# Hybrid SSD and short-convolution block with gated feed-forward network

A Trainium2 kernel in Tile, and a series of changes to it. Each change is traced through the code, then its result is given.

The kernel multiplies the normalised input by column blocks of `w_in`, most of them with a seven-product block scheme in `Pair`, and the rest as plain products in `direct_tile` and, for the step columns, in `steps_pe`. Each FP32 operand is split into a high and a low F32R part, and three TensorE matmuls per product add into one of the eight PSUM banks of tag "sm". Python generators in `side`, `aux` and `scans` weave the convolutions, the state scan and `norm` between matmuls, while ScalarE, VectorE and gpsimd evacuate, split and scale. The `ms` stream then forms the projections and `ffn_phase` the gated feed-forward part, with intermediates in DRAM tiles. The framework allots "pg" pages and banks at first write and derives every semaphore from the recorded reads and writes.

## The inputs

The reference program's inputs, by name, type and shape:

~~~text
x: float32 [1, 1024, 1024]
norm_mix_w: float32 [1, 1024]
w_in: float32 [1, 1024, 10272]
ssd_conv_w: float32 [1, 4, 3072]
ssd_conv_b: float32 [1, 3072]
dt_bias: float32 [1, 32]
a_log: float32 [1, 32]
d_skip: float32 [1, 32]
ssd_norm_w: float32 [1, 2048]
w_ssd_proj: float32 [1, 2048, 1024]
sconv_w: float32 [1, 3, 1024]
w_sconv_proj: float32 [1, 1024, 1024]
w_o: float32 [1, 1024, 1024]
norm_ffn_w: float32 [1, 1024]
w_gate: float32 [1, 1024, 2816]
w_up: float32 [1, 1024, 2816]
w_down: float32 [1, 2816, 1024]
final_norm_w: float32 [1024]
~~~

## The kernel

This version passes the check below. Parts that the changes do not touch are left out, as marked.

~~~python
from contextlib import ExitStack
import concourse.bass as bass
import concourse.tile as tile
from concourse import mybir
from concourse._compat import with_exitstack
from concourse.masks import make_identity, make_upper_triangular
F32 = mybir.dt.float32
F32R = mybir.dt.float32r
AF = mybir.ActivationFunctionType
ALU = mybir.AluOpType
P = 128
S = 1024
D = 1024
KT = D // P
NT = S // P
G = 4
HPG = 8
H = G * HPG
NS = 128
INNER = 2048
XBC0 = INNER
B0 = XBC0 + INNER
# ... lines 23 to 29 left out
FH = 2816
FT = FH // P
EPS = 1e-6
NPAGES = 47
@with_exitstack
def hybrid_block(ctx: ExitStack, tc: tile.TileContext, x, nmw, w_in, cw, cb, dtb, alog, dsk, snw,
                 wssd, scw, wsc, wo, nfw, wg, wu, wd, fnw, out):
    nc = tc.nc
    ET = mybir.EngineType
# ... lines 39 to 41 left out
    cp = ctx.enter_context(tc.tile_pool(name="cp", bufs=1))
    pp = ctx.enter_context(tc.tile_pool(name="pp", bufs=NPAGES))
    sp = ctx.enter_context(tc.tile_pool(name="sp", bufs=2))
    sm = ctx.enter_context(tc.tile_pool(name="sm", bufs=8, space=bass.MemoryType.PSUM))
    dr = ctx.enter_context(tc.tile_pool(name="dr", bufs=1, space=bass.MemoryType.DRAM))
    cnt = [0]
    def nm(s):
        cnt[0] += 1
        return f"{s}_{cnt[0]}"
    def page(s, shape=(P, 1024), dt=F32):
        return pp.tile(list(shape), dt, tag="pg", name=nm(s))
    def bank(s):
        return sm.tile([P, 512], F32, tag="sm", name=nm(s))
    HB = (P, 2, 512)
# ... lines 56 to 65 left out
    def mm3(o, lh, ll, rh, rl, first, last):
        nc.tensor.matmul(o, lh, rh, start=first, stop=False)
        nc.tensor.matmul(o, lh, rl, start=False, stop=False)
        nc.tensor.matmul(o, ll, rh, start=False, stop=last)
    ident = cp.tile([P, P], F32, name="ident")
    make_identity(nc, ident)
    caus = cp.tile([P, P], F32, name="caus")
    make_upper_triangular(nc, caus, val=1.0, diag=True)
    ones = cp.tile([P, 1], F32, name="ones")
    nc.vector.memset(ones, 1.0)
    epst = cp.tile([P, 1], F32, name="epst")
    nc.vector.memset(epst, EPS)
    def rstd_of(ssq, n, s):
        shp = list(ssq.shape)
        v = sp.tile(shp, F32, tag="rv", name=nm(s + "v"))
        nc.vector.tensor_scalar(v, ssq, 1.0 / n, EPS, op0=ALU.mult, op1=ALU.add)
        r = sp.tile(shp, F32, tag="rr", name=nm(s + "r"))
        nc.scalar.activation(r, v, AF.Sqrt)
        nc.vector.reciprocal(r, r)
        q = sp.tile(shp, F32, tag="rq", name=nm(s + "q"))
# ... lines 86 to 99 left out
    def rows_acc(src, s):
        return src, [], sp.tile([P, len(src)], F32, tag="ssq", name=nm(s + "ss"))
    def rows_sq(src, s, engs="aaaa"):
        acc = rows_acc(src, s)
        for e in engs:
            rows_sq_on(e, acc, s)
        return acc
    def rows_scale(src, xn, ssq, act=(), pool=()):
# ... lines 108 to 115 left out
        return xn
    def fill(rows, raw, half, wcol):
        for k in range(KT):
            if k % 2 == 0:
# ... lines 120 to 130 left out
    class Slab:
        def __init__(self, src, shape, s="w"):
            self.src, self.shape, self.s = src, shape, s
            self.st = self.hl = None
# ... lines 135 to 138 left out
        def split(self):
# ... lines 140 to 143 left out
            return self.hl
    def wslab(w, c0, cols=P, r0=0):
        return Slab(w[r0:r0 + D, c0:c0 + cols].rearrange("(k p) f -> p k f", p=P), (P, KT, cols))
    def wrows(w, r0, n, c0, cols):
        return Slab(w[r0:r0 + n * P, c0:c0 + cols].rearrange("(k p) f -> p k f", p=P), (P, n, cols))
    side = []
    def pump(n=1):
        for _ in range(n):
            while side:
                try:
                    next(side[0])
                    break
                except StopIteration:
                    side.pop(0)
    def drain():
        while side:
            pump()
    aux = []
    def pump_aux():
        while aux:
            try:
                next(aux[0])
                break
            except StopIteration:
                aux.pop(0)
    LD, LS = 3, 1
    def run(jobs):
        slabs = [j[0] for j in jobs]
        for i, (slab, pe, ev) in enumerate(jobs):
            slab.split()
            for k in range(i + 1, min(i + 1 + LS, len(slabs))):
                slabs[k].split()
            for k in range(i + 1, min(i + 1 + LD, len(slabs))):
                slabs[k].load()
            wh, wl = slab.hl
            slab.hl = None
            ev(pe(wh, wl))
            del wh, wl
    def every(gen):
        for _ in gen:
            pass
    xt = [page("x") for _ in range(NT)]
    wdt_s = sp.tile([P, KT * H], F32, tag="eb", name="wdts").rearrange("p (k h) -> p k h", h=H)
    warm = cp.tile([P, 1], F32, name="warm")
    nc.scalar.activation(warm, epst, AF.Sqrt)
    for i in range(4):
        nc.sync.dma_start(xt[i], x[i * P:(i + 1) * P, :])
    ra = cp.tile([96, P], F32, name="ra")
    nc.gpsimd.dma_start(ra, cw[0].rearrange("k (i p) -> (k i) p", p=P))
    rb = cp.tile([80, P], F32, name="rb")
    nc.gpsimd.dma_start(rb[0:8, :], nmw.rearrange("o (i p) -> (o i) p", p=P))
    nc.gpsimd.dma_start(rb[8:16, :], nfw.rearrange("o (i p) -> (o i) p", p=P))
    nc.gpsimd.dma_start(rb[16:40, :], cb.rearrange("o (i p) -> (o i) p", p=P))
    nc.gpsimd.dma_start(rb[40:56, :], snw.rearrange("o (i p) -> (o i) p", p=P))
    nc.gpsimd.dma_start(rb[56:80, :], scw[0].rearrange("k (i p) -> (k i) p", p=P))
    def more_loads():
        for i in range(4, NT):
            nc.sync.dma_start(xt[i], x[i * P:(i + 1) * P, :])
    d2 = cp.tile([16, 2], F32, name="d2")
    dtbc = cp.tile([H, 1], F32, name="dtbc")
    al = cp.tile([P, 1], F32, name="al")
    def small_loads():
        nc.gpsimd.dma_start(d2, dsk.rearrange("o (i j) -> (o i) j", j=2))
        nc.gpsimd.dma_start(dtbc, dtb.rearrange("o h -> h o"))
        for q in range(4):
            nc.gpsimd.dma_start(al[32 * q:32 * q + 32, :], alog.rearrange("o h -> h o"))
    rd = cp.tile([16, 2, 64], F32, name="rd")
    cols = cp.tile([P, 192], F32, name="cols")
    cwc = lambda k, i: cols[:, k * 24 + i:k * 24 + i + 1]
    nmc = cols[:, 96:104]
    nfc = cols[:, 104:112]
    cbc = lambda i: cols[:, 112 + i:113 + i]
    snc = lambda i: cols[:, 136 + i:137 + i]
    scc = lambda k, i: cols[:, 152 + k * 8 + i:153 + k * 8 + i]
    dkc = lambda i: cols[:, 176 + i:177 + i]
    ac_d = dr.tile([NT, H, P], F32, name="ac_d")
    e_d = dr.tile([NT, H, P], F32, name="e_d")
    xbc_g = [dr.tile([6 * P, S], F32, name=f"xbc_g{i}") for i in range(G)]
    z_g = [dr.tile([512, S], F32, name=f"z_g{i}") for i in range(G)]
    z_d = [z_g[i // 4][i % 4 * P:i % 4 * P + P, :] for i in range(16)]
    b12_d = dr.tile([2, P, 2, 512], F32, name="b12_d")
    y_g = [dr.tile([512, S], F32, name=f"y_g{i}") for i in range(G)]
    v_g = [dr.tile([512, S], F32, name=f"v_g{i}") for i in range(2)]
    xbc_d = [xbc_g[i // 4][(2 + i % 4) * P:(3 + i % 4) * P, :] for i in range(16)] + \
        [xbc_g[i % 4][i // 4 % 2 * P:i // 4 % 2 * P + P, :] for i in range(16, 24)]
    v_d = [v_g[i // 4][i % 4 * P:i % 4 * P + P, :] for i in range(KT)]
    ga_a, gb_a = dr.tile([D, S], F32, name="ga_a"), dr.tile([D, S], F32, name="gb_a")
    ga_d = [ga_a[i * P:i * P + P, :] for i in range(KT)]
    gb_d = [gb_a[i * P:i * P + P, :] for i in range(KT)]
    rs_d = [dr.tile([4, P], F32, name=f"rs_d{i}") for i in range(2 * G)]
    dtt = cp.tile([P, NT, H], F32, name="dtt")
    wdt = cp.tile([P, NT, H], F32, name="wdt")
    pac = cp.tile([P, NT, H], F32, name="pac")
    V = nc.vector
    def time_steps(ps):
        a = cp.tile([P, 1], F32, name="a")
        nc.scalar.activation(a, al, AF.Exp)
        V.tensor_scalar_mul(a, a, -1.0)
        t1, t2 = page("ts", (P, 4, 256)), page("ts", (P, 4, 256))
        u, e, r, q, ac = t1[:, 0], t1[:, 1], t1[:, 2], t1[:, 3], t2[:, 0]
        raw = page("tr", (H, S))
        for hf in range(2):
            nc.scalar.activation(raw[:, hf * 512:hf * 512 + 512], ps[hf][:H], AF.Identity, bias=dtbc)
        for i in range(4):
            nc.sync.dma_start(u[32 * i:32 * i + 32, :], raw[:, i * 256:i * 256 + 256])
        nc.gpsimd.memset(ac, 1.0)
        nc.gpsimd.memset(ac.rearrange("h (c l) -> h c l", l=P)[:, :, 0:1], 0.0)
        def rest():
            yield
            yield
# ... lines 254 to 298 left out
    halves, norms, kept = {}, [], {}
    def want(i, part):
        if i < 2 * G:
            g, o = i // 2, i % 2 * 512
# ... lines 303 to 317 left out
    def prep_eb(j):
        g, c = items[j]
        if c > 0:
            eb = bufs["e", j] = sp.tile([P, 4, P], F32, tag="eb", name=nm("eb"))
# ... lines 322 to 324 left out
    def prep2(j):
        g, c = items[j]
        ab = bufs[j]
        if 0 < c < NT - 1:
            bufs["c", j] = cd = sp.tile([P, HPG], F32, tag=f"cd{j % 2}", name=nm("cd"))
# ... lines 330 to 339 left out
    def part1(j):
# ... lines 341 to 365 left out
        if not last:
            bh = sp.tile([P, P], F32R, tag="bh", name=nm("bh"))
# ... lines 368 to 373 left out
        cbm = sp.tile([P, P], F32, tag="cbm", name=nm("cbm"))
        V.tensor_mul(cbm, pcb[:, 0:P], caus)
        if not last:
            bl = sp.tile([P, P], F32R, tag="bl", name=nm("bl"))
# ... lines 378 to 389 left out
    def part2(j):
# ... lines 391 to 397 left out
        if not last:
            ns = sp.tile([P, HPG * 64], F32, tag="st", name=nm("st"))
# ... lines 400 to 431 left out
    def norm(g, hf, y0, y1):
        ys, o = (y0, y1), slice(hf * 512, hf * 512 + 512)
        for i in range(2):
            z = page("z", HB)
# ... lines 436 to 440 left out
        for y, z in zip(ys, (zs, z)):
            nc.gpsimd.tensor_mul(y, y, z)
        yield
        yield
# ... lines 445 to 460 left out
        rst = sp.tile([4, P], F32, tag="rst", name=nm("rst"))
        nc.scalar.activation(rst, prt[:4, :P], AF.Copy)
        rd_ = rs_d[2 * g + hf]
        nc.sync.dma_start(rd_, rst)
        rbc = page("rbc", (P, 512))
# ... lines 466 to 469 left out
        for r in range(4):
            z = ys[r // 2][:, r % 2]
            V.scalar_tensor_tensor(z, z, snc(4 * g + r), rbc, op0=ALU.mult, op1=ALU.mult)
            if r % 2:
                yield
                if hf == 0 or r > 1:
                    nc.sync.dma_start(y_g[g][128 * (r - 1):128 * (r + 1), o].rearrange("(r p) l -> p r l", p=P),
                                      ys[r // 2])
        if hf == 0:
            kept[g] = ys
            return
        b11, b21 = kept.pop(g)
        b12, b22 = ys
        t1, t2 = page("s1", HB), page("s2", HB)
        for t, a, b, f in ((t1, b11, b12, "T1"), (t2, t1, b22, "T2"), (b12, b12, b22, "T3"), (b21, b21, t2, "T4")):
            V.tensor_add(t, a, b)
            nc.sync.dma_start(yt_d[f][256 * g:256 * g + 256, :].rearrange("(k p) f -> p k f", p=P), t)
            yield
    def scans():
        def step_norms():
            for n in list(norms):
                if next(n, 0) == 0:
                    norms.remove(n)
        def one(f, j):
            f(j)
            step_norms()
        want(0, 0)
        want(0, 2)
        prep(0)
        prep(1)
        prep_eb(1)
        yield
        prep2(0)
        for j in range(len(items)):
            one(part1, j)
            yield
            if j > 0:
                one(part2, j - 1)
                yield
        one(part2, len(items) - 1)
        yield
        while norms:
            step_norms()
            yield
    def conv_silu(i):
        def f(u):
            acc = page("cv")
            nc.scalar.activation(acc, u, AF.Identity, bias=cbc(i), scale=cwc(3, i))
            yield
            for sh in (1, 2, 3):
                V.scalar_tensor_tensor(acc[:, sh:], u[:, :S - sh], cwc(3 - sh, i), acc[:, sh:],
                                       op0=ALU.mult, op1=ALU.add)
                if sh < 3:
                    yield
            del u
            nc.scalar.activation(acc, acc, AF.Silu)
            nc.scalar.dma_start(xbc_d[i], acc)
            yield
        return f
    def silu_z(i):
        def f(u):
            nc.scalar.activation(u, u, AF.Silu)
            nc.scalar.dma_start(z_d[i], u)
            yield
        return f
    held = {}
    def conv_sc(j):
        def f(u):
            held[j] = u
            return
            yield
        return f
    def conv_sx(j):
        def f(u):
            sc = held[j]
            V.tensor_mul(sc, u, sc)
            yield
            v = held[j] = page("v")
            nc.scalar.activation(v, sc, AF.Copy, scale=scc(2, j))
            yield
            for sh in (1, 2):
                V.scalar_tensor_tensor(v[:, sh:], sc[:, :S - sh], scc(2 - sh, j), v[:, sh:],
                                       op0=ALU.mult, op1=ALU.add)
                yield
        return f
    def conv_sb(j):
        def f(u):
            v = held.pop(j)
            V.tensor_mul(v, u, v)
            nc.sync.dma_start(v_d[j], v)
            yield
            if j in (5, 7):
                aux.append(v_sums(j - 5))
        return f
    def gate_raw(dst):
        hold = []
        def f(ps, hf):
            if hf == 0:
                hold.append(page("gt"))
            nc.scalar.activation(hold[0][:, hf * 512:hf * 512 + 512], ps, AF.Copy)
            if hf:
                nc.scalar.dma_start(dst, hold.pop())
        return f
    NEG_A, NEG_B = (1, 3, 4, 5, 7), (1, 2, 4, 6, 7)
    A_OF = {1: "A11", 2: "A12", 3: "S4", 4: "A22", 5: "S1", 6: "S2", 7: "S3"}
    B_OF = {1: "B11", 2: "B21", 3: "B22", 4: "T4", 5: "T1", 6: "T2", 7: "T3"}
    ORDER = (1, 2, 6, 5, 7, 3, 4)
    def mmc(o, lh, ll, rh, rl, first, last):
        nc.tensor.matmul(o, lh, rh, start=first, stop=False, skip_group_check=True)
        nc.tensor.matmul(o, lh, rl, start=False, stop=False, skip_group_check=True)
        nc.tensor.matmul(o, ll, rh, start=False, stop=last, skip_group_check=True)
# ... lines 581 to 600 left out
    def flat(t):
        return t.rearrange("p a l -> p (a l)")
    def weight_forms(s, kind, kh):
        return {f"{kind}{i}": dr.tile([kh * P, 576], F32, name=f"{s}_d{i}")[:, 0:512] for i in range(1, 5)}
    FU = FT // 2
# ... lines 606 to 608 left out
    def yk(l, k):
        return k // 2 * 4 + 2 * l + k % 2
    def v_sums(k):
        return weight_sums("T", vt_d, [(v_g[0], k * P, v_g[1], k * P, k * P, 256)])
# ... lines 613 to 618 left out
    def blk(w, r, n, c):
        return lambda t: nc.sync.dma_start(
            t, w[r * P:(r + n) * P, c * 512:c * 512 + 512].rearrange("(k p) f -> p k f", p=P))
    def frm(d, f, k, n):
        return lambda t: nc.sync.dma_start(t, d[f][:, k:k + n, :])
    def wfrm(d, f, k, n):
        return lambda t: nc.sync.dma_start(t, d[f][k * P:(k + n) * P, :].rearrange("(k p) f -> p k f", p=P))
# ... lines 626 to 645 left out
        def bank(self, m):
            return self.g.chain["b" if self.n in (1, 6, 7, 4) else "d"][m]
        def pe(self, m):
            n, g = self.n, self.g
            if self.k == 0 and n == 1:
                g.chain.setdefault("b", []).append(bank("gb"))
            if self.k == 0 and n in (2, 5):
                if m == 0:
                    g.chain["d"] = []
                if m % 2 == 0:
                    g.chain["d"] += [bank("gd"), bank("gd")]
            o = self.bank(m)
            mo = slice(m * P, (m + 1) * P)
            (ah, al), (bh, bl) = self.ops
            for k in range(self.w):
                mmc(o, ah[:, k, mo], al[:, k, mo], bh[:, k, :], bl[:, k, :],
                    self.k + k == 0 and n in (1, 2, 5), self.k + k == g.kh - 1 and n in (2, 3, 4))
# ... lines 663 to 668 left out
        def __init__(self, *gemms):
            self.chunks = [c for g in gemms for c in g.chunks]
            self.at = self.ld = self.sp = 0
# ... lines 672 to 678 left out
        def step(self):
            c = self.chunks[self.at]
            self.at += 1
            self.ahead(self.at + 4, self.at + 2)
            if c.g.first is not None:
                c.g.first(c)
            for m in range(4):
                c.pe(m)
            if c.last:
                for m in range(4):
                    c.g.ev(c.n, m, c.bank(m))
            return c
    T = {}
    def put(name, pages):
        T[name] = []
        for pg in pages:
            T[name].append(split(pg, "t", HB))
            yield
    def half_b(name, k):
        h, l = T[name][k // 2]
        return h[:, k % 2, :], l[:, k % 2, :]
    class Pair:
# ... lines 701 to 715 left out
        def source(self, what):
            return {"A1": lambda: self.y.st, "S4": lambda: self.y.st, "S2": lambda: self.s2,
                    "S1": lambda: self.x.st[:, 0:4], "A2": lambda: self.x.st[:, 4:8]}[what]()
        def hi(self, what):
# ... lines 720 to 724 left out
            self.hl[what] = t
            nc.scalar.activation(t[0], self.source(what), AF.Copy)
        def lo(self, what):
            h, l = self.hl.pop(what)
# ... lines 729 to 734 left out
        def pe(self, n):
            ah, al = self.ops.pop(n)
            if n == 1:
                self.b = bank("pb")
            if n in (2, 5):
                self.d = bank("pd")
            o = self.b if n in (1, 6, 7, 4) else self.d
            for k in range(4):
                bh, bl = half_b(B_OF[n], k)
                mmc(o, ah[:, k], al[:, k], bh, bl, k == 0 and n in (1, 2, 5), k == 3 and n in (2, 3, 4))
        def ev(self, n):
            lo, hi = slice(0, 512), slice(512, 1024)
            if n == 1:
                self.u1 = page("u")
                nc.scalar.activation(self.u1[:, lo], self.b, AF.Copy)
            elif n == 2:
                V.tensor_add(self.u1[:, lo], self.u1[:, lo], self.d)
            elif n == 6:
                nc.scalar.activation(self.u1[:, hi], self.b, AF.Copy)
            elif n == 5:
                self.u2 = page("u")
                nc.scalar.activation(self.u2[:, hi], self.d, AF.Copy)
            elif n == 7:
                V.tensor_add(self.u2[:, hi], self.u2[:, hi], self.b)
            elif n == 3:
                V.tensor_add(self.u1[:, hi], self.u1[:, hi], self.d)
                side.append(self.done[0](self.u1))
                self.u1 = self.d = None
            else:
                nc.scalar.activation(self.u2[:, lo], self.b, AF.Copy)
                side.append(self.done[1](self.u2))
                self.u2 = self.b = None
    z_pairs = [Pair(i * P, (silu_z(i), silu_z(i + 1))) for i in range(0, 10, 2)]
    x_pairs = [Pair(XBC0 + i * P, (conv_silu(i), conv_silu(i + 1))) for g in range(G)
               for i in (4 * g, 4 * g + 2)]
    bc_pairs = [Pair(XBC0 + i * P, (conv_silu(i), conv_silu(i + 1))) for i in (16, 18, 20, 22)]
    sc_pairs = [Pair(c0 + j * P, (f(j), f(j + 1))) for j in (0, 2, 4, 6)
                for c0, f in ((SC0, conv_sc), (SX0, conv_sx), (SB0, conv_sb))]
    first = z_pairs[:3]
    rest_p = []
    conv_p = [bc_pairs[0], bc_pairs[2], x_pairs[0], x_pairs[1], x_pairs[2], x_pairs[3], bc_pairs[1], bc_pairs[3]] + \
        x_pairs[4:]
    free_p = sc_pairs + z_pairs[3:]
    while conv_p or free_p:
        if conv_p:
            rest_p.append(conv_p.pop(0))
        if free_p:
            rest_p.append(free_p.pop(0))
    pairs = first + rest_p
    NF = len(first)
    slots = [(p, n) for n in (1, 2, 5, 6, 7, 3, 4) for p in first] + \
        [(p, n) for p in rest_p for n in ORDER]
    STAGES = {1: ((2, "A1", 3), (0, "A1", 2)), 2: (), 6: ((1, "S3", 3), (1, "S2", 3), (2, "S2", 3), (0, "S2", 2)),
              5: ((1, "S1", 3), (2, "S1", 3), (0, "S1", 2)), 7: ((1, "S4", 3), (2, "S4", 3), (0, "S4", 2)), 3: (),
              4: ((2, "A2", 4), (0, "A2", 3))}
    when = {}
    for i, (p, n) in enumerate(slots):
        for stage, what, d in STAGES[n]:
            if p not in first or what not in ("S3", "A1"):
                when.setdefault(i - d, []).append((stage, i, p, what))
        if p in first and n == 5:
            when.setdefault(i - 4, []).append((1, i, p, "S3"))
    def make(i):
        for stage, _, p, what in sorted(when.pop(i, []), key=lambda e: e[:2]):
            (p.lo, p.sums, p.hi)[stage](what)
    loaded = [0]
    def load_pairs(n):
        while loaded[0] < min(n, len(pairs)):
            pairs[loaded[0]].y.load()
            pairs[loaded[0]].x.load()
            loaded[0] += 1
    def slot(i):
        p, n = slots[i]
        p.pe(n)
        p.ev(n)
    z_held = []
    def z_raw(i):
        def f(ps, hf):
            if hf == 0:
                z_held.append((i, page("gt")))
            nc.scalar.activation(z_held[-1][1][:, hf * 512:hf * 512 + 512], ps, AF.Copy)
            if hf and len(z_held) == 3:
                for k, t in z_held:
                    nc.scalar.activation(t, t, AF.Silu)
                    nc.scalar.dma_start(z_d[k], t)
                z_held.clear()
        return f
    direct = [(wslab(w_in, i * P), z_raw(i)) for i in range(10, 16)]
    for j in range(KT):
        direct += [(wslab(w_in, GA0 + j * P), gate_raw(ga_d[j])), (wslab(w_in, GB0 + j * P), gate_raw(gb_d[j]))]
    scan_steps = scans()
    turn, SCAN_STEPS = [0, 0], 2 * G * NT + 1
    def pump_scan(n=1):
        for _ in range(n):
            next(scan_steps, None)
    def direct_hi(slab):
        slab.load()
        slab.hl = page("wh", slab.shape, F32R), page("wl", slab.shape, F32R)
        nc.scalar.activation(slab.hl[0], slab.st, AF.Copy)
    def direct_lo(slab):
        V.tensor_sub(slab.hl[1], slab.st, slab.hl[0].bitcast(F32))
        slab.st = None
    def direct_tile(i):
        slab, ev = direct[i]
        wh, wl = slab.hl
        slab.hl = None
        for hf in range(2):
            ps = bank("pr")
            for k in range(KT):
                bh, bl = half_b(f"B{k // 4 + 1}{hf + 1}", k % 4)
                mm3(ps, wh[:, k, :], wl[:, k, :], bh, bl, k == 0, k == KT - 1)
                turn[0] += 1
                due = turn[0] * SCAN_STEPS // (len(direct) * 2 * KT - 4)
                if due > turn[1]:
                    turn[1] = due
                    pump_scan()
                if k % 8 == 5:
                    pump_aux()
                if i + 1 < len(direct) and (hf, k) == (0, 1):
                    direct_hi(direct[i + 1][0])
                if i + 1 < len(direct) and (hf, k) == (0, 7):
                    direct_lo(direct[i + 1][0])
                if i + 2 < len(direct) and (hf, k) == (0, 2):
                    direct[i + 2][0].load()
            ev(ps, hf)
    TO = {1: (0, 0), 2: (0, 0), 6: (0, 1), 5: (1, 1), 7: (1, 1), 3: (0, 1), 4: (1, 0)}
    class Merge:
        def __init__(self, gd, plus):
            self.gd, self.plus = gd, plus
            self.c, self.g = {}, {}
        def first(self, c):
# ... lines 866 to 869 left out
            if c.k == 0:
                self.g[i, j] = [page("gt", HB) for _ in range(2)]
                for m in range(2):
                    cols_of(self.gd[512 * i + 256 * m:512 * i + 256 * m + 256, :], j, 2)(self.g[i, j][m])
# ... lines 874 to 876 left out
        def ev(self, n, m, o):
            i, j = TO[n]
            if n in (1, 6, 5) and m == 0:
                self.c[i, j] = [page("mc", HB) for _ in range(2)]
            if n == 4:
                t = self.g[i, j][m // 2]
                V.scalar_tensor_tensor(t[:, m % 2, :], t[:, m % 2, :], -1.0, o, op0=ALU.mult, op1=ALU.mult)
                self.c[i, j] = self.g[i, j]
            else:
                t = self.c[i, j][m // 2][:, m % 2, :]
                if n in (1, 6, 5):
                    nc.scalar.activation(t, o, AF.Copy, scale=1.0 if i == j else -1.0)
                else:
                    (V.tensor_add if i == j else V.tensor_sub)(t, t, o)
            if m == 3 and n in (2, 7, 3, 4):
                side.append(self.gated(n, i, j))
        def gated(self, n, i, j):
# ... lines 894 to 925 left out
    my = Merge(ga_a, mv.c)
    def a_raw(w, at):
        return lambda f, k, n: blk(w, at(int(f[2]) - 1, k), n, int(f[1]) - 1)
    def fa_v(f, k, n):
        return wfrm(sc_d, f, k, n) if f[0] == "S" else a_raw(wsc, lambda l, k: 4 * l + k)(f, k, n)
    def fa_y(f, k, n):
        return wfrm(ss_d, f, k, n) if f[0] == "S" else a_raw(wssd, yk)(f, k, n)
    def cols_of(rows, j, n):
        return lambda t: nc.sync.dma_start(t, rows[:, j * 512:j * 512 + 512].rearrange("(k p) l -> p k l", p=P))
# ... lines 935 to 942 left out
    A_IN_C = {"A11": (0, 0), "A12": (1, 0), "A22": (1, 1)}
    def fa_o(f, k, n, now=False):
        return my.c[A_IN_C.get(f, f)][k // 2] if now else None
    def fb_o(f, k, n):
        return wfrm(wo_d, f, k, n) if f[0] == "T" else blk(wo, 4 * (int(f[1]) - 1) + k, n, int(f[2]) - 1)
    h1 = [None] * NT
    hn = [None] * NT
    sq1 = cp.tile([P, NT, 2], F32, name="sq1")
# ... lines 951 to 964 left out
    def h1_rows(half, act):
        ts = range(4 * half, 4 * half + 4)
        s = sp.tile([P, 4], F32, tag="ssq", name=nm("hss"))
# ... lines 968 to 977 left out
    h1_d = [dr.tile([P, D], F32, name=f"h1_d{i}") for i in range(NT)]
    u_d = [dr.tile([P, FU, 512], F32, name=f"u_d{i}") for i in range(7)]
    U_AT = {"A11": 0, "A12": 1, "A22": 2, "S1": 3, "S2": 4, "S3": 5, "S4": 6}
    def ffn_phase():
        T = {}
        nfn = cp.tile([P, KT], F32, name="nfn")
# ... lines 984 to 989 left out
        def wcol(half, k):
            return (nfn if half == k // 4 else nfc)[:, k:k + 1]
        raw0, raw1 = ([], []), ([], [])
        def first_half():
            rows0 = h1_rows(0, (2, 3))
            yield
            yield
            yield from fill(rows0, raw0, 0, wcol)
            yield from put("B11", raw0[0])
            yield from put("B21", raw0[1])
# ... lines 1000 to 1023 left out
        def unit(u):
            raw, opd, cur = {}, {}, {}
            MADE = {"A11": ("A11", None), "A12": ("A12", None), "A22": ("A22", None), "S1": ("A21", "A22"),
# ... lines 1027 to 1041 left out
            def prep(n):
                opd[n] = split(raw[A_OF[n]], "w", (P, 4, 2, P))
            def pe(n):
                h, l = opd.pop(n)
                if n == 1:
                    cur["b"] = [bank("fb") for _ in range(2)]
                if n in (2, 5):
                    cur["d"] = [bank("fd") for _ in range(2)]
                for m in range(2):
                    o = cur["b" if n in (1, 6, 7, 4) else "d"][m]
                    for k in range(4):
                        th, tl = T[B_OF[n]][k // 2]
                        mmc(o, h[:, k, m, :], l[:, k, m, :], th[:, k % 2, :], tl[:, k % 2, :],
                            k == 0 and n in (1, 2, 5), k == 3 and n in (2, 3, 4))
# ... lines 1056 to 1058 left out
            def ev(n):
                b, d = cur.get("b"), cur.get("d")
                if n == 1:
                    cur["c11"] = page("c", HB)
                    for m in range(2):
                        nc.scalar.activation(cur["c11"][:, m, :], b[m], AF.Copy, scale=-1.0)
                elif n == 2:
                    cur["ua"], cur["ub"] = page("ua", HB), page("ub", HB)
                    c = cur.pop("c11")
                    for m in range(2):
                        V.tensor_add(c[:, m, :], c[:, m, :], d[m])
                    gated(c, cur["ua"][:, 0, :])
                elif n == 6:
                    cur["c12"] = page("c", HB)
                    for m in range(2):
                        nc.scalar.activation(cur["c12"][:, m, :], b[m], AF.Copy, scale=-1.0)
                elif n == 5:
                    c = cur["c22"] = page("c", HB)
                    for m in range(2):
                        nc.scalar.activation(c[:, m, :], d[m], AF.Copy)
                elif n == 7:
                    c = cur.pop("c22")
                    for m in range(2):
                        V.tensor_add(c[:, m, :], c[:, m, :], b[m])
                    gated(c, cur["ub"][:, 0, :])
                elif n == 3:
                    c = cur.pop("c12")
                    for m in range(2):
                        V.tensor_sub(c[:, m, :], c[:, m, :], d[m])
                    gated(c, cur["ua"][:, 1, :])
                else:
                    g = page("sg", (P, 512))
                    nc.scalar.activation(g, b[0], AF.Silu)
                    V.tensor_mul(cur["ub"][:, 1, :], b[1], g)
                    ua, ub = cur["ua"], cur["ub"]
                    cur.clear()
                    def sums():
                        us, ut = page("us", HB), page("ut", HB)
                        a11, a21, a22, a12 = ua[:, 0, :], ua[:, 1, :], ub[:, 0, :], ub[:, 1, :]
                        s1, s2, s3, s4 = us[:, 0, :], us[:, 1, :], ut[:, 0, :], ut[:, 1, :]
                        V.tensor_sub(s1, a21, a22)
                        V.tensor_sub(s2, s1, a11)
                        yield
                        V.tensor_sub(s3, a11, a21)
                        V.tensor_add(s4, a12, s2)
                        yield
                        for name, t in (("A11", a11), ("A12", a12), ("A22", a22), ("S1", s1), ("S2", s2), ("S3", s3),
                                        ("S4", s4)):
                            nc.sync.dma_start(u_d[U_AT[name]][:, u, :], t)
                        yield
                    later.append(sums())
            return [(lambda n=n: prep(n), lambda n=n: pe(n), lambda n=n: ev(n)) for n in ORDER], load
        units = [unit(u) for u in range(FU)]
        steps = [s for st, _ in units for s in st]
        loads = [(u, f) for u in range(FU) for f in ("A11", "A12", "S1", "S2", "S3", "S4", "A22")]
        done = [0]
        def load_to(n):
            while done[0] < min(n, len(loads)):
                u, f = loads[done[0]]
                units[u][1](f)
                done[0] += 1
        def early_weights():
            load_to(3)
            yield
            load_to(4)
            steps[0][0]()
            yield
            steps[1][0]()
            load_to(5)
            yield
            load_to(6)
            yield
            steps[2][0]()
            load_to(8)
            yield
            steps[7][0]()
            load_to(9)
            yield
        weights, rows = early_weights(), first_half()
        while ms.at < len(ms.chunks):
            c = ms.step()
            pump(2)
            if c.n in (6, 3) or c.n == 2:
                next(weights, None)
            for _ in range({(7, 0): 2, (7, 2): 4, (4, 0): 6, (4, 2): 2}.get((c.n, c.k), 0)):
                next(rows, None)
        every(weights)
        every(rows)
        rows1 = h1_rows(1, (3,))
        gen = second_half(rows1)
        steps[0][1]()
        steps[0][2]()
        steps[8][0]()
        steps[3][0]()
        steps[1][1]()
        for _ in range(4):
            next(gen, None)
        steps[1][2]()
        for _ in range(4):
            next(gen, None)
        steps[7][1]()
        steps[7][2]()
        next(gen, None)
        steps[8][1]()
        next(gen, None)
        steps[8][2]()
        for s in range(2, 6):
            steps[s][1]()
            steps[s][2]()
            next(gen, None)
            if s < 5:
                steps[s + 2][0]()
                load_to(s + 8)
        every(gen)
        sq = cp.tile([P, NT, 2], F32, name="sqf")
        fo = [None] * NT
        fb = []
        def fa_d(f, k, n):
            return lambda t: nc.sync.dma_start(t, u_d[U_AT[f]][:, k:k + n, :])
        def fb_d(f, k, n):
            return wfrm(w_d, f, k, n) if f[0] == "T" else blk(wd, FU * (int(f[1]) - 1) + k, n, int(f[2]) - 1)
        def ev_d(n, m, o):
            i, j = TO[n]
# ... lines 1182 to 1192 left out
        def rstd2_of(ssq, n, s):
            shp = list(ssq.shape)
            r = sp.tile(shp, F32, tag="rr", name=nm(s + "r"))
            nc.scalar.activation(r, ssq, AF.Sqrt, scale=1.0 / n, bias=epst)
            v = sp.tile(shp, F32, tag="rv", name=nm(s + "v"))
            V.tensor_scalar(v, ssq, 1.0 / n, EPS, op0=ALU.mult, op1=ALU.add)
            V.reciprocal(r, r)
            q = sp.tile(shp, F32, tag="rq", name=nm(s + "q"))
# ... lines 1201 to 1204 left out
        def finish(ms):
            s = sp.tile([P, len(ms), 1], F32, tag="fss", name=nm("fss"))
            V.tensor_add(s, sq[:, ms[0]:ms[-1] + 1, 0:1], sq[:, ms[0]:ms[-1] + 1, 1:2])
            return rstd2_of(s.rearrange("p a b -> p (a b)"), D, "f")
        def out_rows(t, r, n):
# ... lines 1210 to 1219 left out
        def scaled():
            for t in range(4, 8):
                no = slice(512, 1024)
                V.tensor_mul(h1[t][:, no], h1[t][:, no], fb[0][:, no])
                yield
        ds = Stream(Gemm(FU, fa_d, fb_d, ORDER, NEG_B, ev_d))
        rest = steps[6:7] + steps[9:]
        rest[1][0]()
        for i, (_, pe, ev) in enumerate(rest):
            load_to(14 + i)
            while later and next(later[0], 0) == 0:
                later.pop(0)
            if i >= len(rest) - 4:
                ds.ahead(i - len(rest) + 5, i - len(rest) + 2)
            pe()
            ev()
            if i + 2 < len(rest):
                rest[i + 2][0]()
        for gen in later:
            every(gen)
        fb.append(page("fb"))
        while ds.at < len(ds.chunks) - 3:
            q = ds.at
            if q == 0:
                nc.sync.dma_start(fb[0], fnw.partition_broadcast(P))
# ... lines 1245 to 1250 left out
            c = ds.step()
            if c.last and c.n == 7:
                side.append(scaled())
            if c.last and c.n == 3:
                side.append(half_done())
            pump(3 if c.n == 4 else 1)
        drain()
        tail = ds.chunks[ds.at:]
        ds.ahead(len(ds.chunks), len(ds.chunks))
        def fin(m):
            t = 4 + m
            r = finish(range(t, t + 1))
            nc.scalar.activation(fo[t][:, 512:1024], h1[t][:, 512:1024], AF.Copy, scale=r)
            out_rows(t, r, 0)
            nc.sync.dma_start(out[t * P:(t + 1) * P, :], fo[t])
# ... lines 1266 to 1272 left out
    for p in first[1:]:
        p.y.load()
    nc.sync.dma_start(wdt_s, w_in[:, DT0:DT0 + H].rearrange("(k p) f -> p k f", p=P))
    for p in first:
        p.x.load()
    small_loads()
    loaded[0] = NF
    steps_ps, wdt_hl = [], []
    def wdt_split():
        for d in range(2):
            t = sp.tile([P, 512], F32R, tag="st", name=nm("wdt"))
            wdt_hl.append(t[:, 0:KT * H].rearrange("p (k h) -> p k h", h=H))
        nc.scalar.activation(wdt_hl[0], wdt_s, AF.Copy)
        V.tensor_sub(wdt_hl[1], wdt_s, wdt_hl[0].bitcast(F32))
    def steps_pe(hf, part):
        wh, wl = wdt_hl
        if part == 0:
            steps_ps.append(bank("ts"))
        names = ((("B11",), ("B21",)), (("B11", "T1"), ("B22",)))[hf][part]
        todo = [(n, k) for n in names for k in range(4)]
        for j, (n, k) in enumerate(todo):
            bh, bl = half_b(n, k)
            kw = 4 * part + k
            mmc(steps_ps[hf][:H], wh[:, kw, :], wl[:, kw, :], bh, bl, j == 0 and part == 0,
                j == len(todo) - 1 and part == 1)
    a0 = rows_sq(xt[0:4], "x", "avav")
    a1 = rows_acc(xt[4:8], "x")
    del xt
    pc = bank("pc")
    nc.tensor.transpose(pc[:, 0:96], ra, ident[:96, :96])
    nc.tensor.transpose(pc[:, 96:176], rb, ident[:80, :80])
    nc.vector.tensor_copy(cols[:, 0:176], pc[:, 0:176])
    r0 = rows_scale(*a0, act=(3,))
    raw0, raw1 = ([], []), ([], [])
    turned = {}
    def turn_rows(rows, k):
        pt = turned[k] = bank("pt")
        for i in range(4):
            nc.tensor.transpose(pt[:, i * P:(i + 1) * P], rows[i][:, k * P:(k + 1) * P], ident)
    def turned_out(raw, k):
        if k % 2 == 0:
            raw[k // 4].append(page("br", HB))
        o, pt = raw[k // 4][-1][:, k % 2, :], turned.pop(k)
        if k % 2 == 0:
            nc.scalar.activation(o, pt, AF.Copy, scale=nmc[:, k:k + 1])
        else:
            V.tensor_scalar_mul(o, pt, nmc[:, k:k + 1])
# ... lines 1320 to 1328 left out
    for k in range(4, 8):
        turn_rows(r0, k)
    every(put("B11", raw0[0]))
    p0.pe(1)
    wdt_split()
# ... lines 1334 to 1355 left out
    def second_half():
# ... lines 1357 to 1374 left out
        yield
        every(put("B22", raw1[1]))
        yield
        for k in range(2):
            V.tensor_sub(raw1[0][k], raw1[1][k], raw1[0][k])
        every(put("T3", raw1[0]))
        raw1[0].clear()
        raw1[1].clear()
        yield
        for k in range(2):
            V.tensor_sub(raw0[1][k], raw0[1][k], t2[k])
        every(put("T4", raw0[1]))
        raw0[1].clear()
        yield
    gen = second_half()
    turns = {3: 2, 4: 2, 5: 2, 6: 2, 7: 1, 9: 1, 11: 1, 14: 1}
    for i in range(7 * NF):
        if i >= NF:
            slot(i)
        make(i)
        for _ in range(turns.get(i, 0)):
            next(gen, None)
        if i == 2 * NF - 1:
            steps_pe(0, 1)
# ... lines 1399 to 1402 left out
        if i >= 4 * NF + 2:
            pump()
    every(gen)
    def d_skip_columns():
        V.tensor_copy(rd, d2.unsqueeze(2).to_broadcast([16, 2, 64]))
        pd2 = bank("pd2")
        nc.tensor.transpose(pd2[:, 0:16], rd.rearrange("a b c -> a (b c)"), ident[:16, :16])
        V.tensor_copy(cols[:, 176:192], pd2[:, 0:16])
    sums = all_weight_sums()
    n_slots = len(slots)
    for i in range(7 * NF, n_slots):
        slot(i)
        if i == 7 * NF + 4:
            time_steps(steps_ps)
            del steps_ps[:]
        if i == 7 * NF + 14:
            d_skip_columns()
        make(i)
        load_pairs((i + 11) // 7 + 1)
        pump()
        if i % 3 == 0:
            next(sums, None)
        if i % 3 == 1:
            pump_aux()
        left = n_slots - 1 - i
        if left in (4, 3, 2):
            del T[{4: "T2", 3: "T1", 2: "T3"}[left]]
        if left == 9:
            b12 = [page("br", HB) for _ in range(2)]
            for k in range(2):
                nc.sync.dma_start(b12[k], b12_d[k])
        if left == 7:
            direct[0][0].load()
        if left == 4:
            every(put("B12", b12))
        if left == 3:
            direct_hi(direct[0][0])
            direct[1][0].load()
        if left == 2:
            direct_lo(direct[0][0])
            pump_scan()
    every(sums)
    del T["T4"], b12
    for i in range(len(direct)):
        ms.ahead(i - len(direct) + 4, i - len(direct) + 2)
        direct_tile(i)
    T.clear()
    while ms.at < len(gv.chunks) + len(gy.chunks):
        if ms.at == len(gv.chunks) + 3:
            while aux:
                pump_aux()
        ms.step()
        pump_scan({1: 4, 2: 3, 3: 0, 4: 3}.get(ms.at, 2))
        pump(2)
        pump_aux()
    ffn_phase()
_INS = ['x', 'norm_mix_w', 'w_in', 'ssd_conv_w', 'ssd_conv_b', 'dt_bias', 'a_log', 'd_skip', 'ssd_norm_w',
        'w_ssd_proj', 'sconv_w', 'w_sconv_proj', 'w_o', 'norm_ffn_w', 'w_gate', 'w_up', 'w_down', 'final_norm_w']
_OUTS = [((1, 1024, 1024), 'float32')]
def kernel(**inputs):
# ... lines 1463 to 1469 left out
    for name in _INS:
        a = _np.ascontiguousarray(inputs[name])
        arrays[f"in_{name}_dram"] = a
        args.append(nc.dram_tensor(f"in_{name}_dram", a.shape, _mybir.dt.from_np(a.dtype), kind="ExternalInput").ap())
    for i, (shape, dtype) in enumerate(_OUTS):
        dt = _mybir.dt.from_np(_np.dtype(dtype))
        args.append(nc.dram_tensor(f"out_{i}_dram", shape, dt, kind="ExternalOutput").ap())
# ... lines 1477 to 1481 left out
~~~

## The check

Each version is built for the chip and then run in the instruction-level simulator with its race detector on. The run must end, and the outputs must be finite and agree with the reference within bounds. A version can fail by a data race (a PSUM bank conflict among them), a semaphore race, a deadlock, NaN or inf, wrong values, a read of memory that it has not written, or a refusal by the build. The simulator fills memory that was never written with NaN and refuses most reads of bytes that still belong to an earlier tile. Tile gives a tile its slot at its first write; tiles of one tag take their slots in the order in which the code first writes them, while other ready work may be reordered; a deadlock over slots is found when the kernel is built.

## Change 1, to the kernel above

~~~diff
--- before.py
+++ after.py
@@ -187,10 +187,10 @@
     warm = cp.tile([P, 1], F32, name="warm")
     nc.scalar.activation(warm, epst, AF.Sqrt)
     for i in range(4):
-        nc.sync.dma_start(xt[i], x[i * P:(i + 1) * P, :])
-    ra = cp.tile([96, P], F32, name="ra")
+        (nc.scalar if i % 2 else nc.sync).dma_start(xt[i], x[i * P:(i + 1) * P, :])
+    consts = page("c")
+    ra, rb = consts[0:96, 0:P], consts[0:80, P:2 * P]
     nc.gpsimd.dma_start(ra, cw[0].rearrange("k (i p) -> (k i) p", p=P))
-    rb = cp.tile([80, P], F32, name="rb")
     nc.gpsimd.dma_start(rb[0:8, :], nmw.rearrange("o (i p) -> (o i) p", p=P))
     nc.gpsimd.dma_start(rb[8:16, :], nfw.rearrange("o (i p) -> (o i) p", p=P))
     nc.gpsimd.dma_start(rb[16:40, :], cb.rearrange("o (i p) -> (o i) p", p=P))
@@ -207,7 +207,7 @@
         nc.gpsimd.dma_start(dtbc, dtb.rearrange("o h -> h o"))
         for q in range(4):
             nc.gpsimd.dma_start(al[32 * q:32 * q + 32, :], alog.rearrange("o h -> h o"))
-    rd = cp.tile([16, 2, 64], F32, name="rd")
+    rd = sp.tile([P, 512], F32, tag="st", name="rd")[:16, 0:P].rearrange("a (b c) -> a b c", c=64)
     cols = cp.tile([P, 192], F32, name="cols")
     cwc = lambda k, i: cols[:, k * 24 + i:k * 24 + i + 1]
     nmc = cols[:, 96:104]
~~~

This issues two of the first four `x` loads from the scalar queue, places `ra` and `rb` in one "pg" page, and makes `rd` a view of an "st" tile. Two things are to be checked: whether the page behind `consts` leaves enough of the `NPAGES` slots for later pages, and whether `rd` takes and frees its "st" slot in turn with the `wdt` and `ns` tiles.

`consts` takes one "pg" slot at its first gpsimd load. `ra` is columns 0 to 127 of 96 rows, filled by one load of 4 × 24 rows. `rb` is the next 128 columns of 80 rows, filled by loads ending at rows 8, 16, 40, 56 and 80. The two transposes into `pc` therefore read written bytes only, and they are the page's last accessors, after which the slot returns. Neither the loads nor the transposes wait for a later page, and the code before them takes eight `xt` pages, two slabs for each of the three `first` pairs and four pages in `rows_sq`, well below 47. The scalar-queue loads are plain copies whose readers wait for them.

Tag "st" has two slots. First writes run in this order: two `wdt` tiles, `rd`, then `ns`. `time_steps` reads both `ts` banks at slot 25 and `del steps_ps[:]` follows, so every matmul on `wdt` precedes `d_skip_columns` at slot 35, where `rd` takes a slot. Its copy and its transpose into `pd2` both stand there. The first scan call comes at slot 200 of 203, so `ns` finds both slots free.

Verdict: it passes the check.

Result: the version passed the check.

## Change 2, to the kernel above

~~~diff
--- before.py
+++ after.py
@@ -235,15 +235,15 @@
     wdt = cp.tile([P, NT, H], F32, name="wdt")
     pac = cp.tile([P, NT, H], F32, name="pac")
     V = nc.vector
-    def time_steps(ps):
+    def time_steps(ps, dt11):
         a = cp.tile([P, 1], F32, name="a")
         nc.scalar.activation(a, al, AF.Exp)
         V.tensor_scalar_mul(a, a, -1.0)
         t1, t2 = page("ts", (P, 4, 256)), page("ts", (P, 4, 256))
         u, e, r, q, ac = t1[:, 0], t1[:, 1], t1[:, 2], t1[:, 3], t2[:, 0]
         raw = page("tr", (H, S))
-        for hf in range(2):
-            nc.scalar.activation(raw[:, hf * 512:hf * 512 + 512], ps[hf][:H], AF.Identity, bias=dtbc)
+        nc.scalar.activation(raw[:, 0:512], ps[0][:H], AF.Identity, bias=dtbc)
+        V.tensor_add(raw[:, 512:1024], dt11, ps[1][:H])
         for i in range(4):
             nc.sync.dma_start(u[32 * i:32 * i + 32, :], raw[:, i * 256:i * 256 + 256])
         nc.gpsimd.memset(ac, 1.0)
@@ -1132,7 +1132,7 @@
             load_to(8)
             yield
             steps[7][0]()
-            load_to(9)
+            load_to(11)
             yield
         weights, rows = early_weights(), first_half()
         while ms.at < len(ms.chunks):
@@ -1149,26 +1149,27 @@
         steps[0][1]()
         steps[0][2]()
         steps[8][0]()
-        steps[3][0]()
+        seq = [2, 9, 3, 10, 4, 11, 5, 6, 12, 13] + list(range(14, len(steps)))
         steps[1][1]()
         for _ in range(4):
             next(gen, None)
         steps[1][2]()
         for _ in range(4):
             next(gen, None)
+        steps[9][0]()
         steps[7][1]()
         steps[7][2]()
         next(gen, None)
         steps[8][1]()
         next(gen, None)
         steps[8][2]()
-        for s in range(2, 6):
-            steps[s][1]()
-            steps[s][2]()
-            next(gen, None)
-            if s < 5:
-                steps[s + 2][0]()
-                load_to(s + 8)
+        for j in range(6):
+            load_to(12 + j)
+            steps[seq[j]][1]()
+            steps[seq[j]][2]()
+            if j % 2:
+                next(gen, None)
+            steps[seq[j + 2]][0]()
         every(gen)
         sq = cp.tile([P, NT, 2], F32, name="sqf")
         fo = [None] * NT
@@ -1223,10 +1224,9 @@
                 V.tensor_mul(h1[t][:, no], h1[t][:, no], fb[0][:, no])
                 yield
         ds = Stream(Gemm(FU, fa_d, fb_d, ORDER, NEG_B, ev_d))
-        rest = steps[6:7] + steps[9:]
-        rest[1][0]()
+        rest = [steps[i] for i in seq[6:]]
         for i, (_, pe, ev) in enumerate(rest):
-            load_to(14 + i)
+            load_to(18 + i)
             while later and next(later[0], 0) == 0:
                 later.pop(0)
             if i >= len(rest) - 4:
@@ -1278,6 +1278,7 @@
     small_loads()
     loaded[0] = NF
     steps_ps, wdt_hl = [], []
+    dt11 = sp.tile([P, 512], F32, tag="eb", name="dt11")[:H, :]
     def wdt_split():
         for d in range(2):
             t = sp.tile([P, 512], F32R, tag="st", name=nm("wdt"))
@@ -1288,13 +1289,14 @@
         wh, wl = wdt_hl
         if part == 0:
             steps_ps.append(bank("ts"))
-        names = ((("B11",), ("B21",)), (("B11", "T1"), ("B22",)))[hf][part]
-        todo = [(n, k) for n in names for k in range(4)]
-        for j, (n, k) in enumerate(todo):
-            bh, bl = half_b(n, k)
+        ps = steps_ps[hf][:H]
+        name = (("B11", "B21"), ("T1", "B22"))[hf][part]
+        for k in range(4):
+            bh, bl = half_b(name, k)
             kw = 4 * part + k
-            mmc(steps_ps[hf][:H], wh[:, kw, :], wl[:, kw, :], bh, bl, j == 0 and part == 0,
-                j == len(todo) - 1 and part == 1)
+            mmc(ps, wh[:, kw, :], wl[:, kw, :], bh, bl, k == 0 and part == 0, k == 3)
+        if (hf, part) == (0, 0):
+            nc.scalar.activation(dt11, ps, AF.Identity, bias=dtbc)
     a0 = rows_sq(xt[0:4], "x", "avav")
     a1 = rows_acc(xt[4:8], "x")
     del xt
@@ -1413,7 +1415,7 @@
     for i in range(7 * NF, n_slots):
         slot(i)
         if i == 7 * NF + 4:
-            time_steps(steps_ps)
+            time_steps(steps_ps, dt11)
             del steps_ps[:]
         if i == 7 * NF + 14:
             d_skip_columns()
~~~

This saves the biased B11 product in `dt11`, adds it to the second half's steps in `time_steps`, and interleaves the first two FFN units' steps through `seq` with earlier loads. Two things are to be checked: whether `dt11` holds only the part 0 sum and leaves the "eb" slots `scans` needs, and whether both units' open banks leave "sm" slots for `second_half`.

`steps_pe(0, 0)` sums four `k` of B11 and copies the bank plus `dtbc` to `dt11` in the same call. `steps_pe(0, 1)` writes that bank later in the code, so it waits for the read. The page "PSUM — Partial Sum Buffer" of the Trainium skill allows a synchronised read inside a group, and says the last-matmul flag leaves the written-bits set. The second bank drops B11, and `V.tensor_add` with `dt11` restores it with the bias. In "eb" the first writes run `wdt_s`, `dt11`, `eb`; `dt11` is last read at slot 25, so the scan gets both slots.

Each unit opens two `fb` banks at `n` 1 and two `fd` at 2 and again at 5. The ten `next(gen, None)` calls before the loop keep their places. In the loop `steps[3]` makes six banks and `steps[10]` eight of eight. Yet `steps[2]` already reads T2, which by the forms in `norm` needs both B12 and B22, so the second half's transposes precede it; form sums and splits remain. The next bank is wanted by `steps[14]`, after steps 5, 6, 12 and 13 free all eight.

Verdict: it passes the check.

Result: the version passed the check.

## Change 3, to the kernel above

~~~diff
--- before.py
+++ after.py
@@ -807,19 +807,7 @@
         p, n = slots[i]
         p.pe(n)
         p.ev(n)
-    z_held = []
-    def z_raw(i):
-        def f(ps, hf):
-            if hf == 0:
-                z_held.append((i, page("gt")))
-            nc.scalar.activation(z_held[-1][1][:, hf * 512:hf * 512 + 512], ps, AF.Copy)
-            if hf and len(z_held) == 3:
-                for k, t in z_held:
-                    nc.scalar.activation(t, t, AF.Silu)
-                    nc.scalar.dma_start(z_d[k], t)
-                z_held.clear()
-        return f
-    direct = [(wslab(w_in, i * P), z_raw(i)) for i in range(10, 16)]
+    direct = []
     for j in range(KT):
         direct += [(wslab(w_in, GA0 + j * P), gate_raw(ga_d[j])), (wslab(w_in, GB0 + j * P), gate_raw(gb_d[j]))]
     scan_steps = scans()
@@ -844,7 +832,8 @@
                 bh, bl = half_b(f"B{k // 4 + 1}{hf + 1}", k % 4)
                 mm3(ps, wh[:, k, :], wl[:, k, :], bh, bl, k == 0, k == KT - 1)
                 turn[0] += 1
-                due = turn[0] * SCAN_STEPS // (len(direct) * 2 * KT - 4)
+                at = min(turn[0] / (len(direct) * 2 * KT - 4), 1.0)
+                due = int(SCAN_STEPS * at * (1.15 - 0.15 * at))
                 if due > turn[1]:
                     turn[1] = due
                     pump_scan()
~~~

This removes `z_raw` and its six jobs from `direct`, and paces `pump_scan` in `direct_tile` by a quadratic in the fraction of work done. Two things are to be checked: whether every block of `z_d` that `norm` reads is written by a remaining job earlier in the code, and whether the new `due` advances `scan_steps` far enough before later code reads its results.

`z_pairs` runs over `range(0, 10, 2)`, so `silu_z` stores `z_d[0]` to `z_d[9]`. Tiles 10 to 15 were stored only by `z_raw`, and `direct` now holds just the sixteen gate jobs. `z_d[i]` lies in `z_g[i // 4]` at row `i % 4 * 128`, so rows 256 to 511 of `z_g[2]` and all of `z_g[3]` have no writer. `norm` takes two "z" pages of shape `HB` per half. For group 2, first half, the second page covers tiles 10 and 11, whose memory was never written, so the load reads NaN. `z_g[3]` is a second such block, met later because `scans` walks the groups in order.

The new `due` rises by less than 0.3 per turn, so no call is lost. At `at` equal to 1.0, `1.15 - 0.15` falls just under 1 in floating point and `int` gives 64. With the call at `left == 2` that makes 65: the set-up, 32 `part1` and 32 `part2`. Call 42, `part2(19)`, completes group 2's first half, so the unwritten rows are reached.

Verdict: it produces NaN or inf.

Result: the version produced NaN or inf.

~~~text
NonfiniteError: z_g2_121 has 131072 nan elements, 100%
~~~
